# A change to a kernel

A Trainium2 kernel in raw Bass for eight cores. Each change is traced through the code before it is run; then its result is given, and at the end why.

## The inputs

From the reference program:

~~~python
D_MODEL = 1024
BATCH = 8
SEQ = 2048
DEPTH = 2
DEC_BATCH = 128
DEC_SEQ = 8
PAST_LEN = 16384
N_META = 16
D_CONV = D_MODEL
CONV_W = 31
D_POOL = D_MODEL
POOL_WINDOWS = (2, 4, 8, 16)
N_POOL_GROUPS = len(POOL_WINDOWS)
POOL_GC = D_POOL // N_POOL_GROUPS
POOL_MAX = max(POOL_WINDOWS)
D_FF = ((8 * D_MODEL // 3 + 127) // 128) * 128
FFN_CONV_W = 3
D_IN = 2 * D_CONV + D_POOL + 2 * D_MODEL
EPS = 1e-6
def setup_inputs(seed: int = 0) -> dict:
    key = jax.random.key(seed)
    ks = jax.random.split(key, 24)
    f32 = jnp.float32
    nrm = lambda k, shape, s: (jax.random.normal(k, shape, f32) * s)
    return {
        "x_prompt": nrm(ks[0], (BATCH, SEQ, D_MODEL), 1.0),
        "x_sample": nrm(ks[1], (DEC_BATCH, DEC_SEQ, D_MODEL), 1.0),
        "state_conv": nrm(ks[2], (DEPTH, DEC_BATCH, CONV_W - 1, D_CONV), 0.5),
        "state_pool": nrm(ks[3], (DEPTH, DEC_BATCH, POOL_MAX - 1, D_POOL), 1.0),
        "state_ffn": nrm(ks[4], (DEPTH, DEC_BATCH, FFN_CONV_W - 1, 2 * D_FF), 1.0),
        "meta_tokens": nrm(ks[5], (N_META, D_MODEL), 1.0),
        "norm1_g": 1.0 + nrm(ks[6], (DEPTH, D_MODEL), 0.02),
        "w_in": nrm(ks[7], (DEPTH, D_MODEL, D_IN), D_MODEL ** -0.5),
        "conv_dw": nrm(ks[8], (DEPTH, CONV_W, D_CONV), CONV_W ** -0.5),
        "conv_b": nrm(ks[9], (DEPTH, D_CONV), 0.02),
        "ln_g": 1.0 + nrm(ks[10], (DEPTH, D_CONV), 0.02),
        "ln_b": nrm(ks[11], (DEPTH, D_CONV), 0.02),
        "w_conv_out": nrm(ks[12], (DEPTH, D_CONV, D_MODEL), D_CONV ** -0.5),
        "w_pool": nrm(ks[13], (DEPTH, N_POOL_GROUPS, POOL_GC, POOL_GC), POOL_GC ** -0.5),
        "pool_scale": 1.0 + nrm(ks[14], (DEPTH, D_POOL), 0.02),
        "w_out": nrm(ks[15], (DEPTH, D_MODEL, D_MODEL), D_MODEL ** -0.5),
        "norm2_g": 1.0 + nrm(ks[16], (DEPTH, D_MODEL), 0.02),
        "w_up": nrm(ks[17], (DEPTH, D_MODEL, 2 * D_FF), D_MODEL ** -0.5),
        "ffn_dw": nrm(ks[18], (DEPTH, FFN_CONV_W, 2 * D_FF), FFN_CONV_W ** -0.5),
        "w_down": nrm(ks[19], (DEPTH, D_FF, D_MODEL), D_FF ** -0.5),
        "final_g": 1.0 + nrm(ks[20], (D_MODEL,), 0.02),
    }
~~~

## The kernel

This version passes the check below. Parts that the changes do not touch are left out, as marked.

~~~python
import numpy as np
from contextlib import ExitStack
import concourse.bass as bass
import concourse.mybir as mybir
from concourse.bass_utils import run_bass_kernel_spmd
F32 = mybir.dt.float32
BF16 = mybir.dt.bfloat16
AF = mybir.ActivationFunctionType
ALU = mybir.AluOpType
D = 1024
NCH = 8
SEQ = 2048
NMETA = 16
NSEQ = 16
DSEQ = 8
NS = NSEQ * DSEQ
NTOK = NMETA + SEQ + NS
DEPTH = 2
DFF = 2816
NF = 22
# ... lines 21 to 26 stand in the diff
MAXT = 1168
V_N1G, V_CB, V_LNG, V_LNB, V_PS, V_N2G, V_FG = 0, 2, 4, 6, 8, 10, 12
NVEC = 13
class Seg:
    def __init__(self, kind, lo, n, pc):
        self.kind, self.lo, self.n, self.pc = kind, lo, n, pc
class Tile:
    def __init__(self, idx, lo, n, segs):
        self.idx, self.lo, self.n, self.segs = idx, lo, n, segs
class Group:
    def __init__(self, idx, p0, pw, has_s):
        self.idx, self.p0, self.pw, self.has_s = idx, p0, pw, has_s
        self.first, self.last = idx == 0, has_s
        self.tg = pw + (NS if has_s else 0)
        self.tiles = [Tile(i, 512 * i, 512, [Seg("P", 512 * i, 512, 0)]) for i in range(pw // 512)]
        lo = 512 * (pw // 512)
        segs = [Seg("P", lo, pw - lo, 0)] if lo < pw else []
# ... lines 44 to 48 left out
        self.end = self.nt - 1
GROUPS = [Group(0, 0, 1024, False), Group(1, 1024, 1040, True)]
class Sig:
    def __init__(self, handle, name, old, step=1):
        self.sem, self.name, self.step = handle, name, step
        self.at = old.at if old else {}
        self.known, self.count = bool(old), 0
    def hit(self, key):
        self.count += self.step
        self.at[key] = self.count
        return self.sem
class Engine:
    def __init__(self, eng):
        self.e, self.seen = eng, {}
    def wait_ge(self, sig, key):
        v = sig.at[key] if sig.known else sig.at.get(key, 0)
# ... lines 65 to 73 stand in the diff
        self.es = es = ExitStack()
        self.old = old
        di = lambda name, shape: nc.dram_tensor(name, shape, F32, kind="ExternalInput").ap()
        do = lambda name, shape: nc.dram_tensor(name, shape, F32, kind="ExternalOutput").ap()
        a = self.ap = {}
        a["tokens"] = di("tokens", [128, NCH * NTOK])
# ... lines 80 to 96 left out
        a["nfp"] = do("nfp", [DEPTH, 128, 2 * NF * 2])
        a["ncs_old"] = do("ncs_old", [DEPTH, NSEQ, 22, D])
        a["nps_old"] = do("nps_old", [DEPTH, NSEQ, 7, D])
        a["ncs"] = do("ncs", [DEPTH, 128, NCH * NS])
        a["nps"] = do("nps", [DEPTH, 128, NCH * NS])
        a["nfs"] = do("nfs", [DEPTH, 128, 2 * NF * 2 * NSEQ])
# ... lines 103 to 115 stand in the diff
        self.fw = [sb(f"fw{l}", [128, 2 * NF, 3], F32) for l in range(DEPTH)]
        self.hista = [sb(f"hista{l}", [128, NCH, 30]) for l in range(DEPTH)]
        self.histz = [sb(f"histz{l}", [128, NCH, 15]) for l in range(DEPTH)]
        self.histf = [sb(f"histf{l}", [128, 2 * NF, 2]) for l in range(DEPTH)]
        self.sffn = sb("sffn", [128, 2 * NF, 2 * NSEQ])
        self.x = sb("x", [128, NCH, MAXT], F32)
        self.h = sb("h", [128, NCH, MAXT])
        self.sq = [sb(f"sq{i}", [128, 512]) for i in range(3)]
        self.f = [sb(f"f{i}", [128, 512], F32) for i in range(4)]
        self.awid = awid = 30 + 1040 + NSEQ * 38
        with ExitStack() as one:
            self.cs = one.enter_context(nc.sbuf_tensor("cs", [128, NCH, MAXT], BF16))
            with ExitStack() as four:
                self.shift = [four.enter_context(nc.sbuf_tensor("shift0", [128, 4, self.awid], BF16))]
            self.pm = one.enter_context(nc.sbuf_tensor("pm", [128, NCH, MAXT], BF16))
            self.sconv = one.enter_context(nc.sbuf_tensor("sconv", [128, NCH, NSEQ * 30], BF16))
            self.spool = one.enter_context(nc.sbuf_tensor("spool", [128, NCH, NSEQ * 15], BF16))
        self.act = sb("act", [128, NF, MAXT])
        zwid, fwid = 15 + 1040 + NSEQ * 23, 2 + 1040 + NSEQ * 10
        with ExitStack() as two:
            sbt = lambda name, shape, dt=BF16: two.enter_context(nc.sbuf_tensor(name, shape, dt))
            self.vext = [sbt(f"vext{i}", [128, fwid]) for i in range(2)]
            self.gext = [sbt(f"gext{i}", [128, fwid]) for i in range(2)]
# ... lines 139 to 147 stand in the diff
        self.lnB = sb("lnB", [128, MAXT], F32)
        self.lz = [sb("lz0", [128, 512], F32)]
        self.lnrest = sb("lnrest", [128, 4 * awid - 4 * MAXT - 1024])
        with ExitStack() as six:
# ... lines 152 to 158 stand in the diff
        self.aext = [b[:, 3:] for b in self.aful]
        self.lsg = [sb(f"lsg{i}", [128, 512], F32) for i in range(3)]
        self.lz += [sb(f"lz{i}", [128, 512], F32) for i in (1, 2)]
        was = old.s if old else {}
        self.s = {n: Sig(es.enter_context(nc.semaphore(f"s_{n}")), n, was.get(n)) for n in SIGS}
        dma = lambda n: Sig(es.enter_context(nc.semaphore(n)), n, was.get(n), 16)
# ... lines 165 to 171 left out
        self.pool, self.sp = Engine(nc.gpsimd), Engine(nc.sync)
        self.plan = weight_plan(a)
        self.wi = {tag: i for i, (tag, _, _) in enumerate(self.plan)}
        self.bk = old.bk if old else {}
def weight_plan(a):
    plan = []
    for G in GROUPS:
        for l in range(DEPTH):
            g = G.idx
            win, wup, wdn = a["w_in"][l], a["w_up"][l], a["w_down"][l]
# ... lines 182 to 191 stand in the diff
            for q in range(4):
                plan.append((("wo", g, l, q), a["w_out"][l, q], 8))
            for q in range(11):
                plan.append((("uv", g, l, q), wup[q], 8))
                plan.append((("ug", g, l, q), wup[11 + q], 8))
# ... lines 197 to 201 left out
def xcols(G, t):
    lo = NCH * (G.p0 + t.lo)
    return slice(lo, lo + NCH * t.n)
def sview(t, G, H):
    w = H + DSEQ
    return t[:, H + G.pw:H + G.pw + NSEQ * w].rearrange("p (s w) -> p s w", w=w)
def ext(t, G, H, seg, back):
    if seg.kind == "P":
        lo = H + seg.lo - back
        return t[:, lo:lo + seg.n]
    return sview(t, G, H)[:, :, H - back:H - back + DSEQ]
def cols(b, seg):
    v = b[:, seg.pc:seg.pc + seg.n]
    return v if seg.kind == "P" else v.rearrange("p (s t) -> p s t", t=DSEQ)
def tails(G, t, H):
    out = []
    for seg in t.segs if G.last else []:
        if seg.kind == "P":
            lo = max(seg.lo, G.pw - H)
            if seg.lo + seg.n > lo:
                out.append((0, seg.pc + lo - seg.lo, seg.lo + seg.n - lo, lo - (G.pw - H)))
        else:
            out.append((1, seg.pc, seg.n, 0))
    return out
# ... lines 226 to 232 left out
def pe_program(K):
    nc, pe, S, bk = K.nc, K.pe, K.s, K.bk
    freed = {}
    ring = [0]
    def take(name):
        b = ring[0] % NRING
        ring[0] += 1
        bk[name] = b
        return b
# ... lines 242 to 251 left out
    def weight(*tag):
        i = K.wi[tag]
        pe.wait_ge(K.wload[i % NSLOT], i)
        return K.wslot[i % NSLOT]
    def dense(b, w, cc, src, t, sig, key, nkc=8):
        for kc in range(nkc):
            ins = nc.tensor.matmul(K.bank[b][:, 0:t.n], lhsT=w[:, kc, 128 * cc:128 * (cc + 1)], rhs=src[:, kc, t.lo:t.lo + t.n],
                                   start=(kc == 0), stop=(kc == nkc - 1))
        ins.then_inc(S[sig].hit(key), 1)
    pe.wait_ge(S["const"], "all")
    for G in GROUPS:
        g = G.idx
        for l in range(DEPTH):
            norm("n1", G, l)
            def conv(c):
                r, w = K.shift[c % 2], K.dcv[c % 2]
                pe.wait_ge(S["dcv"], (g, l, c))
                for t in G.tiles:
                    i = (g, l, c, t.idx)
                    b = take(("cv",) + i)
                    if b in freed:
                        pe.wait_ge(*freed[b])
                    pe.wait_ge(K.rin[c % 2], (g, l, c))
                    for seg in t.segs:
                        for j in range(CJ):
                            for q in range(4):
                                ins = nc.tensor.matmul(cols(K.bank[b][32 * q:32 * q + 32, :], seg), lhsT=w[:, 4 * j + q, :],
                                                       rhs=ext(r[:, q, :], G, 30, seg, 4 * j), start=(j == 0), stop=(j == CJ - 1))
                    ins.then_inc(S["cv"].hit(i), 1)
                    freed[b] = (S["cs"], i)
            for q in range(4):
                wa, wg = weight("za", g, l, q), weight("zg", g, l, q)
# ... lines 284 to 301 left out
            def ln_sums():
                u = hook[0] - 2
                hook[0] += 1
                if sum_unit(G, u):
                    t, c = sum_unit(G, u)
                    i = (g, l, t.idx, c)
                    if c == 0 and t.idx > 0:
                        pe.wait_ge(S["lna"], (g, l, t.idx - 1))
                    elif c == 0 and "ln" in freed:
                        pe.wait_ge(*freed["ln"])
                        pe.wait_ge(*freed["bank6"])
                    elif c == 0:
                        pe.wait_ge(*freed["bank6"])
                    pe.wait_ge(S["cs"], (g, l, c, t.idx))
                    nc.tensor.matmul(K.bank[6][:, 0:t.n], lhsT=K.onesD[:, :], rhs=K.cs[:, c, t.lo:t.lo + t.n],
                                     start=(c == 0), stop=(c == NCH - 1))
                    pe.wait_ge(S["lsq"], i)
                    nc.tensor.matmul(K.bank[7][:, 0:t.n], lhsT=K.onesD[:, :], rhs=K.sq[sq_slot(K, ("ln",) + i)][:, 0:t.n],
# ... lines 320 to 372 stand in the diff
                for cc in range(2):
                    for t in G.tiles:
                        i = (g, l, 2 * q + cc, t.idx)
                        b = take(("wco",) + i)
                        if b in freed:
                            pe.wait_ge(*freed[b])
                        pe.wait_ge(S["cso"], (g, l, t.idx, NCH - 1))
# ... lines 380 to 386 left out
            for q in range(4):
                wo = weight("wo", g, l, q)
# ... lines 389 to 399 left out
            def gate_conv(f, t):
# ... lines 401 to 407 left out
                for seg in t.segs:
                    for k in range(3):
                        ins = nc.tensor.matmul(cols(K.bank[b], seg), lhsT=K.d3[f % 2][:, k, :], rhs=ext(K.gext[f % 2], G, 2, seg, 2 - k),
# ... lines 411 to 413 left out
            for q in range(11):
                wv, wg = weight("uv", g, l, q), weight("ug", g, l, q)
# ... lines 416 to 451 left out
def act_program(K):
    nc, act, S, bk = K.nc, K.act_e, K.s, K.bk
# ... lines 454 to 487 left out
    for G in GROUPS:
        g = G.idx
        for l in range(DEPTH):
            norm("n1", G, l)
            def conv_out(c):
                for t in G.tiles:
                    i = (g, l, c, t.idx)
                    act.wait_ge(S["cv"], i)
                    nc.scalar.activation(out=K.cs[:, c, t.lo:t.lo + t.n], in_=K.bank[bk.get(("cv",) + i, 0)][:, 0:t.n], func=AF.Identity,
                                         bias=K.vecs[:, c, V_CB + l:V_CB + l + 1]).then_inc(S["cs"].hit(i), 1)
# ... lines 498 to 509 left out
            def ln_work():
                u = hook[0]
                hook[0] += 1
                if sum_unit(G, u):
                    t, c = sum_unit(G, u)
                    act.wait_ge(S["cs"], (g, l, c, t.idx))
                    square(("ln", g, l, t.idx, c), K.cs[:, c, t.lo:t.lo + t.n], t.n, "lsq")
                for t in G.tiles:
                    i = (g, l, t.idx)
                    if u == ab_hook(G, t.idx):
                        act.wait_ge(S["ls"], i + (NCH - 1,))
                        if sds:
                            act.wait_ge(S["rs"], sds[-1])
                        if t.idx > 0:
                            act.wait_ge(S["lna"], (g, l, t.idx - 1))
                        nc.scalar.activation(out=K.f[0][:, 0:t.n], in_=K.bank[6][:, 0:t.n], func=AF.Square).then_inc(S["lm2"].hit(i), 1)
                        act.wait_ge(S["lvar"], i)
                        nc.scalar.activation(out=K.f[0][:, 0:t.n], in_=K.f[1][:, 0:t.n], func=AF.Sqrt,
                                             bias=K.epsc[:, 0:1]).then_inc(S["lsd"].hit(i), 1)
                j = u - apply_hook(G, 0)
                if 0 <= j < NCH * G.nt:
                    ln_apply(j)
            def ln_apply(j):
# ... lines 533 to 535 left out
                if j == 0:
                    act.wait_ge(S["cv"], (g, l, NCH - 1, G.end))
# ... lines 538 to 540 left out
                act.wait_ge(S["lu2"], i)
                u_ = K.f[1 + j % 3]
                gc, bc = K.vecs[:, c, V_LNG + l:V_LNG + l + 1], K.vecs[:, c, V_LNB + l:V_LNB + l + 1]
                nc.scalar.activation(out=K.lsg[k % 3][:, 0:t.n], in_=u_[:, 0:t.n], func=AF.Sigmoid, scale=gc, bias=bc)
                nc.scalar.activation(out=K.lz[k % 3][:, 0:t.n], in_=u_[:, 0:t.n], func=AF.Identity, scale=gc,
                                     bias=bc).then_inc(S["lz"].hit(i), 1)
                lsgs.append((S["cso"], i))
# ... lines 548 to 586 stand in the diff
                        bk[("sg", "b") + i] = s
# ... lines 588 to 593 stand in the diff
                for t in G.tiles:
                    i = (g, l, d, t.idx)
                    act.wait_ge(S["ga"], i)
                    s = sg_take()
                    bk[("sg", "c") + i] = s
                    nc.scalar.activation(out=K.sg[s][:, 0:t.n], in_=K.bank[bk.get(("ga",) + i, 0)][:, 0:t.n],
                                         func=AF.Sigmoid).then_inc(S["sgc"].hit(i), 1)
# ... lines 601 to 617 left out
            for f in range(NF):
                for t in G.tiles:
# ... lines 620 to 625 left out
                    for x, side, fc in ((K.vext[f % 2], "uv", f), (K.gext[f % 2], "ug", NF + f)):
# ... lines 627 to 634 left out
                        for seg in t.segs:
                            ins = nc.scalar.activation(out=ext(x, G, 2, seg, 0), in_=cols(b, seg), func=AF.Copy)
                        ins.then_inc(S["vx" if side == "uv" else "gx"].hit(i), 1)
                        if side == "uv":
# ... lines 639 to 642 left out
                            nc.scalar.activation(out=K.acc[k % 4][:, 0:t.n], in_=b[:, 0:t.n], func=AF.Identity,
                                                 scale=K.fw[l][:, f, 2:3]).then_inc(S["av"].hit(i), 1)
# ... lines 645 to 650 left out
def dve_program(K):
    nc, dve, S, bk = K.nc, K.dve, K.s, K.bk
    def norm(kind, G, l, v):
        for t in G.tiles:
            i = (kind, G.idx, l, t.idx)
            dve.wait_ge(S["sd"], i)
            if hns:
                dve.wait_ge(*hns[-1])
            nc.vector.reciprocal(out=K.f[1][:, 0:t.n], in_=K.f[0][:, 0:t.n]).then_inc(S["rs"].hit(i), 1)
            dve.wait_ge(S["rs"], i)
            for c in range(NCH):
                x = K.x[:, c, t.lo:t.lo + t.n]
                sig, key = ("yf", (G.idx, t.idx, c)) if kind == "fin" else ("hn", i + (c,))
                nc.vector.scalar_tensor_tensor(out=x if kind == "fin" else K.h[:, c, t.lo:t.lo + t.n], in0=x, scalar=K.vecs[:, c, v:v + 1],
                                               in1=K.f[1][:, 0:t.n], op0=ALU.mult, op1=ALU.mult).then_inc(S[sig].hit(key), 1)
            hns.append((S[sig], key))
    def fill(G, buf, H, hist, state, sig, key):
        if G.first:
            ins = nc.vector.memset(buf[:, 0:H], 0.0)
        else:
            ins = nc.vector.tensor_copy(out=buf[:, 0:H], in_=hist)
# ... lines 672 to 684 stand in the diff
            if l == 0:
                for t in G.tiles:
                    dve.wait_ge(K.xin[t.idx], g)
            if G.has_s:
                dve.wait_ge(S["stin"], ("p", l))
# ... lines 690 to 693 left out
            for c in range(NCH):
                ae = K.aext[c % 2]
                if c == 0 and (g, l) != (0, 0):
                    pg, pl_ = (g, l - 1) if l else (g - 1, DEPTH - 1)
                    dve.wait_ge(S["cso"], (pg, pl_, GROUPS[pg].end, NCH - 1))
                if c > 1:
                    dve.wait_ge(S["cv"], (g, l, c - 2, G.end))
# ... lines 701 to 710 left out
                for t in G.tiles:
# ... lines 712 to 717 left out
                    for seg in t.segs:
                        ins = nc.vector.tensor_tensor(out=ext(ae, G, 30, seg, 0), in0=cols(ba, seg), in1=cols(s, seg), op=ALU.mult)
# ... lines 720 to 722 left out
                    nc.vector.tensor_copy(out=K.hista[l][:, c, :], in_=ae[:, G.pw:G.pw + 30]).then_inc(S["sha"].hit((g, l, c)), 1)
            hook = [0]
            def ln_work():
                u = hook[0]
                hook[0] += 1
                for t in G.tiles:
                    i = (g, l, t.idx)
                    if u == ab_hook(G, t.idx):
                        A, B = K.lnA[:, t.lo:t.lo + t.n], K.lnB[:, t.lo:t.lo + t.n]
                        dve.wait_ge(S["lm2"], i)
                        dve.wait_ge(S["ls"], i + (NCH - 1,))
                        dve.wait_ge(*hns[-1])
                        if t.idx > 0:
                            dve.wait_ge(S["lsd"], (g, l, t.idx - 1))
                        nc.vector.tensor_tensor(out=K.f[1][:, 0:t.n], in0=K.bank[7][:, 0:t.n], in1=K.f[0][:, 0:t.n],
                                                op=ALU.subtract).then_inc(S["lvar"].hit(i), 1)
                        dve.wait_ge(S["lsd"], i)
                        nc.vector.reciprocal(out=A, in_=K.f[0][:, 0:t.n]).then_inc(S["lu"].hit(("A",) + i), 1)
                        dve.wait_ge(S["lu"], ("A",) + i)
                        nc.vector.scalar_tensor_tensor(out=B, in0=K.bank[6][:, 0:t.n], scalar=-1.0, in1=A, op0=ALU.mult,
                                                       op1=ALU.mult).then_inc(S["lna"].hit(i), 1)
                j = u - apply_hook(G, 0)
                if 0 <= j < NCH * G.nt:
                    t, c = G.tiles[j // NCH], j % NCH
                    i = (g, l, t.idx, c)
                    dve.wait_ge(S["lna"], (g, l, t.idx))
                    if j >= 3:
                        t3, c3 = G.tiles[(j - 3) // NCH], (j - 3) % NCH
                        dve.wait_ge(S["lz"], (g, l, t3.idx, c3))
                    elif j == 0:
                        dve.wait_ge(S["lna"], (g, l, G.end))
                    u_ = K.f[1 + j % 3]
                    nc.vector.tensor_tensor(out=u_[:, 0:t.n], in0=K.cs[:, c, t.lo:t.lo + t.n], in1=K.lnA[:, t.lo:t.lo + t.n],
                                            op=ALU.mult).then_inc(S["lu"].hit(i), 1)
                    dve.wait_ge(S["lu"], i)
                    nc.vector.tensor_tensor(out=u_[:, 0:t.n], in0=u_[:, 0:t.n], in1=K.lnB[:, t.lo:t.lo + t.n],
                                            op=ALU.add).then_inc(S["lu2"].hit(i), 1)
                j -= 2
                if 0 <= j < NCH * G.nt:
                    t, c = G.tiles[j // NCH], j % NCH
                    i = (g, l, t.idx, c)
                    k = bk.get(("ls",) + i, 0)
# ... lines 765 to 808 stand in the diff
                        nc.vector.scalar_tensor_tensor(out=K.pm[:, d, t.lo:t.lo + t.n], in0=K.bank[bk.get(("wp",) + i, 0)][:, 0:t.n],
                                                       scalar=K.vecs[:, d, V_PS + l:V_PS + l + 1],
                                                       in1=K.sg[bk.get(("sg", "b") + i, 0)][:, 0:t.n], op0=ALU.mult,
                                                       op1=ALU.mult).then_inc(S["pm"].hit(i), 1)
            while hook[0] < apply_hook(G, NCH * G.nt) + 2:
                ln_work()
            for d in range(NCH):
                for t in G.tiles:
                    i = (g, l, d, t.idx)
                    dve.wait_ge(S["wco"], i)
                    dve.wait_ge(S["sgc"], i)
                    s, pm = K.sg[bk.get(("sg", "c") + i, 0)][:, 0:t.n], K.pm[:, d, t.lo:t.lo + t.n]
                    nc.vector.tensor_tensor(out=s, in0=K.bank[bk.get(("wco",) + i, 0)][:, 0:t.n], in1=s, op=ALU.mult).then_inc(S["gam"].hit(i), 1)
                    dve.wait_ge(S["gam"], i)
                    dve.wait_ge(S["pm"], i)
                    nc.vector.tensor_tensor(out=pm, in0=s, in1=pm, op=ALU.add).then_inc(S["gat"].hit(i), 1)
# ... lines 825 to 829 left out
                    nc.vector.tensor_tensor(out=x, in0=K.bank[bk.get(("wo",) + i, 0)][:, 0:t.n], in1=x, op=ALU.add).then_inc(S["xo"].hit(i), 1)
# ... lines 831 to 843 left out
            for f in range(NF):
# ... lines 845 to 858 left out
                for t in G.tiles:
# ... lines 860 to 863 left out
                    for k, sig in ((1, "vt1"), (0, "vt")):
                        for seg in t.segs:
                            ins = nc.vector.scalar_tensor_tensor(out=cols(a, seg), in0=ext(ve, G, 2, seg, 2 - k), scalar=K.fw[l][:, f, k:k + 1],
                                                                 in1=cols(a, seg), op0=ALU.mult, op1=ALU.add)
                        ins.then_inc(S[sig].hit(i), 1)
                        if k == 1:
                            dve.wait_ge(S["vt1"], i)
# ... lines 871 to 873 left out
                if not G.last:
                    dve.wait_ge(S["vx"], (g, l, f, G.end))
                    dve.wait_ge(S["gx"], (g, l, f, G.end))
                    nc.vector.tensor_copy(out=K.histf[l][:, f, :], in_=ve[:, G.pw:G.pw + 2])
                    nc.vector.tensor_copy(out=K.histf[l][:, NF + f, :], in_=ge[:, G.pw:G.pw + 2]).then_inc(S["shf"].hit((g, l, f)), 1)
            gate(*late)
            for d in range(NCH):
                for t in G.tiles:
                    i = (g, l, d, t.idx)
                    x = K.x[:, d, t.lo:t.lo + t.n]
                    dve.wait_ge(S["dn"], i)
# ... lines 885 to 891 stand in the diff
    P_.memset(K.ident[:], 0.0).then_inc(S["const"].hit("zero"), 1)
    pool.wait_ge(S["const"], "zero")
    P_.affine_select(out=K.ident[:], in_=K.ident[:], pattern=[[-1, 128]], compare_op=ALU.not_equal, fill=1.0, base=0,
                     channel_multiplier=1).then_inc(S["const"].hit("ident"), 1)
    pool.wait_ge(S["const"], "ident")
    P_.tensor_copy(out=K.identb[:], in_=K.ident[:])
# ... lines 898 to 911 stand in the diff
        if i >= NSLOT:
            kind, g, l, q = K.plan[i - NSLOT][0][0:4]
            pool.wait_ge(S[kind], (g, l, 2 * q + 1, GROUPS[g].end))
        P_.dma_start(out=K.wslot[i % NSLOT][:, 0:nkc, :].rearrange("p c n -> p (c n)"),
                     in_=src[:, 0:256 * nkc]).then_inc(K.wload[i % NSLOT].hit(i), 16)
    for i, (tag, _, _) in enumerate(K.plan):
        kind, g, l, q = tag[0:4]
        if i == 2:
            pool.wait_ge(K.xin[0], 0)
        if (kind, q) == ("zg", 1) and GROUPS[g].has_s:
            pg, pl_ = (g, l - 1) if l else (g - 1, DEPTH - 1)
            if pg >= 0:
                pool.wait_ge(S["dn"], (pg, pl_, NCH - 1, GROUPS[pg].end))
            P_.dma_start(out=K.sconv[:].rearrange("p c n -> p (c n)"), in_=K.ap["state_conv"][l]).then_inc(S["stin"].hit(("c", l)), 16)
            P_.dma_start(out=K.spool[:].rearrange("p c n -> p (c n)"), in_=K.ap["state_pool"][l]).then_inc(S["stin"].hit(("p", l)), 16)
            P_.dma_start(out=K.sffn[:].rearrange("p c n -> p (c n)"), in_=K.ap["state_ffn"][l]).then_inc(S["sfin"].hit(l), 16)
        load_weight(i)
def sp_program(K):
    nc, sp, S, a = K.nc, K.sp, K.s, K.ap
# ... lines 931 to 943 left out
    for G in GROUPS:
# ... lines 945 to 949 left out
        for l in range(DEPTH):
            if G.first:
                sp.wait_ge(S["glu"], (g, l, 0, G.end))
                nc.sync.dma_start(out=a["ncs_old"][l], in_=a["old_conv"][l]).then_inc(S["scopy"].hit(("c", l)), 16)
                nc.sync.dma_start(out=a["nps_old"][l], in_=a["old_pool"][l]).then_inc(S["scopy"].hit(("p", l)), 16)
            for c in range(NCH):
                if c > 1:
                    sp.wait_ge(S["cv"], (g, l, c - 2, G.end))
                sp.wait_ge(S["fha"], (g, l, c))
                sp.wait_ge(S["glu"], (g, l, c, G.end))
                for q in range(4):
                    for sh in range(4):
                        nc.sync.dma_start(out=K.shift[c % 2][32 * sh:32 * sh + 32, q, 0:wid],
                                          in_=K.aful[c % 2][32 * q:32 * q + 32, 3 - sh:3 - sh + wid]).then_inc(K.rin[c % 2].hit((g, l, c)), 16)
# ... lines 964 to 970 stand in the diff
                nc.sync.dma_start(out=a["nfp"][l], in_=v3(K.tailF[0][:])).then_inc(S["fout"].hit(("nfp", l)), 16)
                nc.sync.dma_start(out=a["nfs"][l], in_=v3(K.tailF[1][:])).then_inc(S["fout"].hit(("nfs", l)), 16)
        for t in G.tiles:
            sp.wait_ge(S["yf"], (g, t.idx, NCH - 1))
            nc.sync.dma_start(out=a["y"][:, xcols(G, t)].rearrange("p (c n) -> p c n", n=t.n), in_=K.x[:, :, t.lo:t.lo + t.n]
                              ).then_inc(K.yout[t.idx].hit(g), 16)
    sp.wait_ge(S["scopy"], ("p", DEPTH - 1))
    sp.wait_ge(S["mout"], ("nps", DEPTH - 1))
    sp.wait_ge(S["fout"], ("nfs", DEPTH - 1))
    for t in GROUPS[-1].tiles:
        sp.wait_ge(K.yout[t.idx], GROUPS[-1].idx)
def emit(old=None):
# ... lines 983 to 989 stand in the diff
    K.es.close()
    return K
def build():
    return emit(emit(None)).nc
def kernel(x_prompt, x_sample, state_conv, state_pool, state_ffn, meta_tokens,
# ... lines 995 to 1011 left out
    vecs = np.stack([norm1_g[0], norm1_g[1], conv_b[0], conv_b[1], ln_g[0], ln_g[1], ln_b[0], ln_b[1],
# ... lines 1013 to 1015 left out
    wp = f(w_pool).reshape(DEPTH, 4, 2, 128, 256).transpose(0, 1, 3, 2, 4).reshape(DEPTH, 4, 128, 512)
# ... lines 1017 to 1021 left out
    tiles = [(G.p0 + t.lo, t.n) for G in GROUPS for t in G.tiles]
    xp, xs, sc, sp, sf, mt = f(x_prompt), f(x_sample), f(state_conv), f(state_pool), f(state_ffn), f(meta_tokens)
# ... lines 1024 to 1050 left out
~~~

## The check

Each version is built for the chip and then run in the instruction-level simulator with its race detector on. The run must end, and the outputs must be finite and agree with the reference within bounds. A version can fail by a data race, a semaphore race, a deadlock, NaN or inf, wrong values, a read of memory that it has not written, or a refusal by the build. The simulator fills memory that was never written with NaN and refuses most reads of bytes that still belong to an earlier tile.

## Change 1, to the kernel above

~~~diff
--- before.py
+++ after.py
@@ -21,6 +21,7 @@
 CW = 31
 CJ = 8
 PWIN = (2, 4, 8, 16)
+PSTEPS = (("z", 3), ("z", 2), ("g", 3), ("z", 1), ("g", 2), ("z", 0), ("g", 1), ("g", 0))
 EPS = 1e-6
 NSLOT = 6
 NRING = 6
@@ -65,9 +66,9 @@
         if v > self.seen.get(sig.name, 0):
             self.e.wait_ge(sig.sem, v)
             self.seen[sig.name] = v
-SIGS = ("const zsq za zg cv zp pc wp gb wco ga wo ls uv ug gc dn "
-        "sq sd sga cs zx pb sgb sgc lsq lm2 lsd lz av gx vx gl "
-        "rs hn fha sha glu fhz shz lvar lna lu lu2 cso et pbf pm gat xo mask dcv d3 fhf shf vt1 vt am xd yf gam").split()
+SIGS = ("const zsq za zg cv zp wp gb wco ga wo ls uv ug gc dn "
+        "sq sd sga cs zx sgb sgc lsq lm2 lsd lz av gx vx gl "
+        "rs hn fha sha glu fhz shz lvar lna lu lu2 cso et pb ps pm gat xo mask dcv d3 fhf shf vt1 vt am xd yf gam").split()
 class P:
     def __init__(self, old=None):
         self.nc = nc = bass.Bass("TRN2", target_bir_lowering=False)
@@ -103,13 +104,11 @@
         sb = lambda name, shape, dt=BF16: es.enter_context(nc.sbuf_tensor(name, shape, dt))
         self.bank = [es.enter_context(nc.psum_tensor(f"bank{i}", [128, 512], F32)) for i in range(8)]
         self.wslot = [sb(f"wslot{i}", [128, 8, 256]) for i in range(NSLOT)]
-        self.ident = sb("ident", [128, 128], F32)
         self.identb = sb("identb", [128, 128])
         self.onesD = sb("onesD", [128, 128])
         self.epsc = sb("epsc", [128, 1], F32)
-        self.pd = [[sb(f"pd{g}{i}", [128, 128]) for i in range(2)] for g in range(4)]
         self.rr = [sb(f"rr{g}", [128, 16], F32) for g in range(4)]
-        self.rm1 = [sb(f"rm1{g}", [128, 16], F32) for g in range(4)]
+        self.wsum = [sb(f"wsum{i}", [128, 528], F32) for i in range(2)]
         self.vecs = sb("vecs", [128, NCH, NVEC], F32)
         self.cw = [sb(f"cw{l}", [128, NCH, CJ * 4], F32) for l in range(DEPTH)]
         self.mask = sb("mask", [128, 32])
@@ -139,9 +138,11 @@
             self.acc = [sbt(f"acc{i}", [128, 512], F32) for i in range(4)]
             self.gl = [sbt(f"gl{i}", [128, 512], F32) for i in range(3)]
             self.d3 = [sbt(f"dg{i}", [128, 3, 128]) for i in range(2)]
-        self.zext = [sb(f"zext{i}", [128, zwid]) for i in range(2)]
+        self.zext = [sb(f"zext{i}", [128, zwid]) for i in range(4)]
         self.pbuf = sb("pbuf", [128, 2, MAXT])
         self.sg = [sb(f"sg{i}", [128, 512], F32) for i in range(3)]
+        with ExitStack() as zero:
+            self.ident = zero.enter_context(nc.sbuf_tensor("ident", [128, 128], F32))
         with ExitStack() as five:
             self.shift.append(five.enter_context(nc.sbuf_tensor("shift1", [128, 4, awid], BF16)))
         self.lnA = sb("lnA", [128, MAXT], F32)
@@ -152,7 +153,7 @@
             self.tailF = [six.enter_context(nc.sbuf_tensor(f"tailF{i}", [128, 2 * NF, n], F32)) for i, n in enumerate((2, 2 * NSEQ))]
         self.tailA = [sb(f"tailA{i}", [128, NCH, n], F32) for i, n in enumerate((30, NS))]
         self.tailP = [sb(f"tailP{i}", [128, NCH, n], F32) for i, n in enumerate((15, NS))]
-        self.et = [sb(f"et{i}", [128, 16], F32) for i in range(2)]
+        self.et = [sb("et0", [128, 16], F32)]
         with ExitStack() as three:
             self.aful = [three.enter_context(nc.sbuf_tensor(f"aext{i}", [128, 3 + awid], BF16)) for i in range(2)]
             self.dcv = [three.enter_context(nc.sbuf_tensor(f"dcv{i}", [128, CJ * 4, 32], BF16)) for i in range(2)]
@@ -182,10 +183,12 @@
             for q in range(4):
                 plan.append((("za", g, l, q), win[q], 8))
                 plan.append((("zg", g, l, q), win[4 + q], 8))
-            for q in range(4):
-                plan.append((("zp", g, l, q), win[8 + q], 8))
-                plan.append((("wp", g, l, q), a["w_pool"][l, q], 2))
-                plan.append((("gb", g, l, q), win[16 + q], 8))
+            for step, q in PSTEPS:
+                if step == "z":
+                    plan.append((("zp", g, l, q), win[8 + q], 8))
+                else:
+                    plan.append((("gb", g, l, q), win[16 + q], 8))
+                    plan.append((("wp", g, l, q), a["w_pool"][l, q], 2))
             for q in range(4):
                 plan.append((("wco", g, l, q), a["w_conv_out"][l, q], 8))
                 plan.append((("ga", g, l, q), win[12 + q], 8))
@@ -320,53 +323,38 @@
                                      start=(c == 0), stop=(c == NCH - 1)).then_inc(S["ls"].hit(i), 1)
                     if t.idx == G.end and c == NCH - 1:
                         freed["ln"] = freed["bank6"] = (S["lna"], (g, l, t.idx))
-            for q in range(4):
-                win = PWIN[q]
-                wz = weight("zp", g, l, q)
+            for step, q in PSTEPS:
+                if step == "z":
+                    wz = weight("zp", g, l, q)
+                    for cc in range(2):
+                        for t in G.tiles:
+                            i = (g, l, 2 * q + cc, t.idx)
+                            b = take(("zp",) + i)
+                            if b in freed:
+                                pe.wait_ge(*freed[b])
+                            dense(b, wz, cc, K.h, t, "zp", i)
+                            freed[b] = (S["zx"], i)
+                            ln_sums()
+                    if q == 3:
+                        conv(NCH - 1)
+                    continue
+                wg, wp = weight("gb", g, l, q), weight("wp", g, l, q)
                 for cc in range(2):
                     for t in G.tiles:
                         i = (g, l, 2 * q + cc, t.idx)
-                        b = take(("zp",) + i)
+                        b = take(("gb",) + i)
                         if b in freed:
                             pe.wait_ge(*freed[b])
-                        dense(b, wz, cc, K.h, t, "zp", i)
-                        freed[b] = (S["zx"], i)
+                        dense(b, wg, cc, K.h, t, "gb", i)
+                        freed[b] = (S["sgb"], i)
                         ln_sums()
-                if q == 0:
-                    conv(NCH - 1)
-                for cc in range(2):
-                    pe.wait_ge(S["fhz"], (g, l, 2 * q + cc))
-                    for t in G.tiles:
-                        i = (g, l, 2 * q + cc, t.idx)
-                        b = take(("pc",) + i)
-                        if b in freed:
-                            pe.wait_ge(*freed[b])
-                        pe.wait_ge(S["zx"], i)
-                        for seg in t.segs:
-                            for j in range(win):
-                                ins = nc.tensor.matmul(cols(K.bank[b], seg), lhsT=K.pd[q][0 if j == 0 else 1][:, :],
-                                                       rhs=ext(K.zext[cc], G, 15, seg, j), start=(j == 0), stop=(j == win - 1))
-                        ins.then_inc(S["pc"].hit(i), 1)
-                        freed[b] = (S["pbf"], i) if G.first and t.idx == 0 else (S["pb"], i)
-                        ln_sums()
-                wp, wg = weight("wp", g, l, q), weight("gb", g, l, q)
-                for cc in range(2):
-                    for t in G.tiles:
-                        i = (g, l, 2 * q + cc, t.idx)
                         b = take(("wp",) + i)
                         if b in freed:
                             pe.wait_ge(*freed[b])
                         for c2 in range(2):
                             pe.wait_ge(S["pb"], (g, l, 2 * q + c2, t.idx))
-                            if G.first and t.idx == 0:
-                                pe.wait_ge(S["pbf"], (g, l, 2 * q + c2, t.idx))
                         dense(b, wp, cc, K.pbuf, t, "wp", i, nkc=2)
                         freed[b] = (S["pm"], i)
-                        b = take(("gb",) + i)
-                        if b in freed:
-                            pe.wait_ge(*freed[b])
-                        dense(b, wg, cc, K.h, t, "gb", i)
-                        freed[b] = (S["sgb"], i)
                         ln_sums()
             for q in range(4):
                 wc, wg = weight("wco", g, l, q), weight("ga", g, l, q)
@@ -548,39 +536,25 @@
             if G.last and l > 0:
                 act.wait_ge(S["mout"], ("nps", l - 1))
                 act.wait_ge(S["fout"], ("nfs", l - 1))
-            for q in range(4):
+            for step, q in PSTEPS:
                 for cc in range(2):
                     for t in G.tiles:
                         c = 2 * q + cc
                         i = (g, l, c, t.idx)
                         ln_work()
-                        act.wait_ge(S["zp"], i)
-                        bz = K.bank[bk.get(("zp",) + i, 0)]
-                        if q > 0:
-                            act.wait_ge(S["pc"], (g, l, c - 2, G.end))
-                            if not G.last:
-                                act.wait_ge(S["shz"], (g, l, c - 2))
-                            if G.first:
-                                act.wait_ge(S["pbf"], (g, l, c - 2, 0))
-                        for kind, pl, m, tl in tails(G, t, 15):
-                            nc.scalar.activation(out=K.tailP[kind][:, c, tl:tl + m], in_=bz[:, pl:pl + m], func=AF.Copy)
-                        for seg in t.segs:
-                            ins = nc.scalar.activation(out=ext(K.zext[cc], G, 15, seg, 0), in_=cols(bz, seg), func=AF.Copy)
-                        ins.then_inc(S["zx"].hit(i), 1)
-                if q == 0:
-                    conv_out(NCH - 1)
-                for cc in range(2):
-                    for t in G.tiles:
-                        i = (g, l, 2 * q + cc, t.idx)
-                        ln_work()
-                        act.wait_ge(S["pc"], i)
-                        if q > 0:
-                            act.wait_ge(S["wp"], (g, l, 2 * q - 1, t.idx))
-                        nc.scalar.activation(out=K.pbuf[:, cc, t.lo:t.lo + t.n], in_=K.bank[bk.get(("pc",) + i, 0)][:, 0:t.n],
-                                             func=AF.Copy).then_inc(S["pb"].hit(i), 1)
-                for cc in range(2):
-                    for t in G.tiles:
-                        i = (g, l, 2 * q + cc, t.idx)
+                        if step == "z":
+                            act.wait_ge(S["zp"], i)
+                            bz = K.bank[bk.get(("zp",) + i, 0)]
+                            if q < 2:
+                                act.wait_ge(S["pb"], (g, l, c + 4, G.end))
+                                if not G.last:
+                                    act.wait_ge(S["shz"], (g, l, c + 4))
+                            for kind, pl, m, tl in tails(G, t, 15):
+                                nc.scalar.activation(out=K.tailP[kind][:, c, tl:tl + m], in_=bz[:, pl:pl + m], func=AF.Copy)
+                            for seg in t.segs:
+                                ins = nc.scalar.activation(out=ext(K.zext[c % 4], G, 15, seg, 0), in_=cols(bz, seg), func=AF.Copy)
+                            ins.then_inc(S["zx"].hit(i), 1)
+                            continue
                         ln_work()
                         act.wait_ge(S["gb"], i)
                         s = sg_take()
@@ -588,6 +562,8 @@
                         nc.scalar.activation(out=K.sg[s][:, 0:t.n], in_=K.bank[bk.get(("gb",) + i, 0)][:, 0:t.n],
                                              func=AF.Sigmoid).then_inc(S["sgb"].hit(i), 1)
                         sgs.append((S["pm"], i))
+                if (step, q) == ("z", 3):
+                    conv_out(NCH - 1)
             while hook[0] < apply_hook(G, NCH * G.nt):
                 ln_work()
             for d in range(NCH):
@@ -672,13 +648,17 @@
         if G.has_s:
             ins = nc.vector.tensor_copy(out=sview(buf, G, H)[:, :, 0:H], in_=state.rearrange("p (s r) -> p s r", r=H))
         ins.then_inc(S[sig].hit(key), 1)
-    hns = []
+    hns, wsums = [], []
     dve.wait_ge(S["const"], "all")
     for q in range(4):
         ins = nc.vector.tensor_copy(out=K.mask[32 * q:32 * q + 32, :], in_=K.ident[32 * q:32 * q + 32, 32 * q:32 * q + 32])
     ins.then_inc(S["mask"].hit("all"), 1)
     dve.wait_ge(S["mask"], "all")
     dve.wait_ge(S["pin"], "all")
+    for d in range(NCH):
+        ps = K.vecs[:, d, V_PS:V_PS + DEPTH]
+        nc.vector.tensor_scalar(out=ps, in0=ps, scalar1=1.0 / PWIN[d // 2], scalar2=None, op0=ALU.mult).then_inc(S["et"].hit(("scale", d)), 1)
+    dve.wait_ge(S["et"], ("scale", NCH - 1))
     for G in GROUPS:
         g = G.idx
         for l in range(DEPTH):
@@ -765,44 +745,87 @@
                     dve.wait_ge(S["lz"], i)
                     nc.vector.tensor_tensor(out=K.cs[:, c, t.lo:t.lo + t.n], in0=K.lz[k][:, 0:t.n], in1=K.lsg[k][:, 0:t.n],
                                             op=ALU.mult).then_inc(S["cso"].hit(i), 1)
-            for q in range(4):
-                for cc in range(2):
-                    c = 2 * q + cc
-                    if q > 0:
-                        dve.wait_ge(S["pc"], (g, l, c - 2, G.end))
-                        if not G.last:
-                            dve.wait_ge(S["shz"], (g, l, c - 2))
-                        if G.first:
-                            dve.wait_ge(S["pbf"], (g, l, c - 2, 0))
-                    if g > 0:
-                        dve.wait_ge(S["shz"], (g - 1, l, c))
-                    fill(G, K.zext[cc], 15, K.histz[l][:, c, :], K.spool[:, c, :], "fhz", (g, l, c))
-                    for t in G.tiles:
-                        ln_work()
-                    if not G.last:
-                        dve.wait_ge(S["zx"], (g, l, c, G.end))
-                        nc.vector.tensor_copy(out=K.histz[l][:, c, :], in_=K.zext[cc][:, G.pw:G.pw + 15]).then_inc(S["shz"].hit((g, l, c)), 1)
+            def window(q, cc, t):
+                i, win = (g, l, 2 * q + cc, t.idx), PWIN[q]
+                z = K.zext[(2 * q + cc) % 4]
+                dve.wait_ge(S["zx"], i)
+                dve.wait_ge(S["fhz"], (g, l, 2 * q + cc))
+                if t.idx > 0:
+                    dve.wait_ge(S["zx"], (g, l, 2 * q + cc, t.idx - 1))
+                if q < 3:
+                    dve.wait_ge(S["wp"], (g, l, 2 * q + 3, t.idx))
+                for seg in t.segs:
+                    out = cols(K.pbuf[:, cc, t.lo:t.lo + t.n], seg)
+                    if win == 2:
+                        ins = nc.vector.tensor_tensor(out=out, in0=ext(z, G, 15, seg, 1), in1=ext(z, G, 15, seg, 0), op=ALU.subtract)
+                        continue
+                    if wsums:
+                        dve.wait_ge(*wsums[-1])
+                    src, step, n = z, 1, 0
+                    while step < win:
+                        early = win - 2 * step
+                        dst = K.wsum[n % 2]
+                        if seg.kind == "P":
+                            o = dst[:, 0:seg.n + early]
+                            if step == 1:
+                                a, b = (z[:, 15 + seg.lo - early - k:15 + seg.lo + seg.n - k] for k in (0, 1))
+                            else:
+                                a, b = src[:, step:step + seg.n + early], src[:, 0:seg.n + early]
+                        else:
+                            w = DSEQ + early
+                            o = dst[:, 0:NSEQ * w].rearrange("p (s w) -> p s w", w=w)
+                            if step == 1:
+                                a, b = (sview(z, G, 15)[:, :, 15 - early - k:23 - k] for k in (0, 1))
+                            else:
+                                v = src[:, 0:NSEQ * (w + step)].rearrange("p (s w) -> p s w", w=w + step)
+                                a, b = v[:, :, step:step + w], v[:, :, 0:w]
+                        key = i + (seg.kind, step)
+                        nc.vector.tensor_tensor(out=o, in0=a, in1=b, op=ALU.add).then_inc(S["ps"].hit(key), 1)
+                        dve.wait_ge(S["ps"], key)
+                        src, step, n = dst, 2 * step, n + 1
+                    total = src[:, 0:seg.n] if seg.kind == "P" else src[:, 0:NS].rearrange("p (s w) -> p s w", w=DSEQ)
+                    ins = nc.vector.scalar_tensor_tensor(out=out, in0=ext(z, G, 15, seg, 0), scalar=-float(win), in1=total, op0=ALU.mult,
+                                                         op1=ALU.add)
+                    if seg is not t.segs[-1]:
+                        ins.then_inc(S["ps"].hit(i + (seg.kind, "out")), 1)
+                        wsums.append((S["ps"], i + (seg.kind, "out")))
+                if G.first and t.idx == 0:
+                    ins.then_inc(S["et"].hit(i), 1)
+                    dve.wait_ge(S["et"], i)
+                    if win == 2:
+                        ins = nc.vector.memset(K.pbuf[:, cc, 0:1], 0.0)
+                    else:
+                        nc.vector.tensor_tensor(out=K.et[0][:, 0:15], in0=total[:, 0:15], in1=K.rr[q][:, 0:15],
+                                                op=ALU.mult).then_inc(S["et"].hit(i + ("m",)), 1)
+                        dve.wait_ge(S["et"], i + ("m",))
+                        ins = nc.vector.scalar_tensor_tensor(out=K.pbuf[:, cc, 0:15], in0=z[:, 15:30], scalar=-float(win), in1=K.et[0][:, 0:15],
+                                                             op0=ALU.mult, op1=ALU.add)
+                ins.then_inc(S["pb"].hit(i), 1)
+                wsums.append((S["pb"], i))
+            for step, q in PSTEPS:
+                if step == "z":
+                    for cc in range(2):
+                        c = 2 * q + cc
+                        if q < 2 and not G.last:
+                            dve.wait_ge(S["shz"], (g, l, c + 4))
+                        if g > 0:
+                            dve.wait_ge(S["shz"], (g - 1, l, c))
+                        fill(G, K.zext[c % 4], 15, K.histz[l][:, c, :], K.spool[:, c, :], "fhz", (g, l, c))
+                        for t in G.tiles:
+                            ln_work()
+                    continue
                 for cc in range(2):
                     for t in G.tiles:
-                        i = (g, l, 2 * q + cc, t.idx)
-                        ln_work()
-                        if G.first and t.idx == 0:
-                            dve.wait_ge(S["zx"], i)
-                            dve.wait_ge(S["pc"], i)
-                            dve.wait_ge(S["pb"], i)
-                            if pbfs:
-                                dve.wait_ge(S["pbf"], pbfs[-1])
-                            nc.vector.tensor_tensor(out=K.et[0][:, 0:15], in0=K.zext[cc][:, 15:30], in1=K.rm1[q][:, 0:15], op=ALU.mult)
-                            nc.vector.tensor_tensor(out=K.et[1][:, 0:15], in0=K.bank[bk.get(("pc",) + i, 0)][:, 0:15], in1=K.rr[q][:, 0:15],
-                                                    op=ALU.mult).then_inc(S["et"].hit(i), 1)
-                            dve.wait_ge(S["et"], i)
-                            nc.vector.tensor_tensor(out=K.pbuf[:, cc, 0:15], in0=K.et[0][:, 0:15], in1=K.et[1][:, 0:15],
-                                                    op=ALU.add).then_inc(S["pbf"].hit(i), 1)
-                            pbfs.append(i)
+                        window(q, cc, t)
+                    if not G.last:
+                        c = 2 * q + cc
+                        dve.wait_ge(S["zx"], (g, l, c, G.end))
+                        nc.vector.tensor_copy(out=K.histz[l][:, c, :], in_=K.zext[c % 4][:, G.pw:G.pw + 15]).then_inc(S["shz"].hit((g, l, c)), 1)
                 for cc in range(2):
                     for t in G.tiles:
                         d = 2 * q + cc
                         i = (g, l, d, t.idx)
+                        ln_work()
                         ln_work()
                         dve.wait_ge(S["wp"], i)
                         dve.wait_ge(S["sgb"], i)
@@ -885,7 +908,6 @@
                     nc.vector.tensor_tensor(out=x, in0=K.bank[bk.get(("dn",) + i, 0)][:, 0:t.n], in1=x, op=ALU.add).then_inc(S["xd"].hit(i), 1)
             dve.wait_ge(S["xd"], (g, l, NCH - 1, G.end))
         norm("fin", G, 0, V_FG)
-pbfs = []
 def pool_program(K):
     nc, pool, S = K.nc, K.pool, K.s
     P_ = nc.gpsimd
@@ -898,14 +920,10 @@
     P_.memset(K.onesD[:], 1.0 / D)
     P_.memset(K.epsc[:], EPS)
     for g, win in enumerate(PWIN):
-        P_.tensor_scalar(out=K.pd[g][0][:], in0=K.ident[:], scalar1=1.0 / win - 1.0, scalar2=None, op0=ALU.mult)
-        P_.tensor_scalar(out=K.pd[g][1][:], in0=K.ident[:], scalar1=1.0 / win, scalar2=None, op0=ALU.mult)
-        P_.memset(K.rr[g][:], 1.0)
-        P_.memset(K.rm1[g][:], 0.0).then_inc(S["const"].hit(("r", g)), 1)
+        P_.memset(K.rr[g][:], 1.0).then_inc(S["const"].hit(("r", g)), 1)
         pool.wait_ge(S["const"], ("r", g))
         for t in range(win - 1):
             P_.memset(K.rr[g][:, t:t + 1], float(win) / (t + 1))
-            P_.memset(K.rm1[g][:, t:t + 1], float(win) / (t + 1) - 1.0)
     P_.memset(K.epsc[:], EPS).then_inc(S["const"].hit("all"), 1)
     def load_weight(i):
         tag, src, nkc = K.plan[i]
@@ -964,7 +982,7 @@
             if G.last:
                 nc.sync.dma_start(out=a["ncp"][l], in_=v3(K.tailA[0][:])).then_inc(S["mout"].hit(("ncp", l)), 16)
                 nc.sync.dma_start(out=a["ncs"][l], in_=v3(K.tailA[1][:])).then_inc(S["mout"].hit(("ncs", l)), 16)
-                sp.wait_ge(S["zx"], (g, l, NCH - 1, G.end))
+                sp.wait_ge(S["zx"], (g, l, 1, G.end))
                 nc.sync.dma_start(out=a["npp"][l], in_=v3(K.tailP[0][:])).then_inc(S["mout"].hit(("npp", l)), 16)
                 nc.sync.dma_start(out=a["nps"][l], in_=v3(K.tailP[1][:])).then_inc(S["mout"].hit(("nps", l)), 16)
                 sp.wait_ge(S["gx"], (g, l, NF - 1, G.end))
@@ -983,7 +1001,6 @@
     K = P(old)
     pe_program(K)
     act_program(K)
-    pbfs.clear()
     dve_program(K)
     pool_program(K)
     sp_program(K)
~~~

### Trace

1. The diff in order.
 - `PSTEPS` is added. `SIGS` drops pc and pbf, adds ps, and moves pb to the DVE names.
 - `ident` becomes a short-lived tensor just ahead of `shift1`. `pd` and `rm1` go, `wsum` (2 x 528 fp32) comes, `zext` goes from 2 to 4 buffers, and `et` becomes one buffer.
 - `weight_plan` and the PE loop follow `PSTEPS`; the pooling matmuls go.
 - ACT writes `zext[c % 4]` and no longer writes `pbuf`.
 - DVE scales V_PS by 1/win and computes windows into `pbuf`.
 - Pool setup shrinks. SP waits for `zx` of channel 1.

2. Space. Bytes per partition:
 - `wslot` through `mask`: 24576+256+256+4+256+4224+416+2048+64 = 32100.
 - `fw` through `f`: 1056+960+480+352+2816+37376+18688+3072+8192 = 72992, giving 105092.
 - `act` is 51392 and covers the `one` block (48896), giving 156484.
 - `zext` 4 x 2846 = 11384, `pbuf` 4672, `sg` 6144, then `shift1` or its replacements 13424: 192108. The `two` block (25488) lies inside this.
 - Tails 9632, `et0` 64, then `aful` and `dcv` 6724+4096 = 10820: 212624.

 The usable space is about 208 KiB. Rounding each tensor up to 32 bytes adds about 208 (epsc 28, fw 32, histz 32, histf 32, zext 8, lnrest 16, aful 60), giving 212832. It fits only barely; a coarser rounding would not fit, so some risk stays.

3. Does early release of `ident` hurt? Its 512 bytes coincide with the starts of `shift1` and `lnA`. Its printed readers are the Pool `affine_select` and the Pool copy to `identb`, before `const` "all", and the DVE mask copies after it. `shift1` is first written by SP after `fha` (0,0,1), which DVE signals after the mask. The lines building `d3` are left out; `identb` is still there for them. Nothing printed reads `ident` late.

4. The larger `zext` moves `pbuf` and `sg` against `vext`, `gext`, `acc`, `gl` and `d3`. Can FFN data meet pool data? `acc0` now overlaps `zext3` and `pbuf`, `gl` overlaps `sg`, and `d3` overlaps `lnA`. Pool readers end at `pm`, and `sg` is last read before `gat`. The FFN's ACT writes follow `xo` and the second norm. In the other direction, fills and `zx` follow `dve.wait_ge(S["xd"], ...)` and the next norm. All pairs are separated by that chain.

5. Weights. The plan per step gives zp, or gb then wp; PE calls `weight("zp")`, or `weight("gb")` then `weight("wp")`. The order is equal: zp3, zp2, gb3, wp3, zp1, and so on. Reuse at i-6 waits for channel 2q+1 of that kind, the last signalled inside that weight's use. Closed.

6. `zext` reuse. The steps z3, z2, g3, z1, g2, z0, g1, g0 use slots 2/3, 0/1, then 2/3 for z1 and 0/1 for z0. ACT at z1, c=2, waits `pb` (g,l,6,end) and, outside the last group, `shz` (g,l,6). Both come from DVE's g3 step. For z0, c=0, it waits on channel 4. DVE's fill for z1 follows its g3 `pm` work, whose `wp` wait implies `pb` of channels 6 and 7, so its own reads are over even in the last group where no `shz` wait is made. Across layers the `pb`, `wp`, `pm`, norm chain orders z3 after the old readers.

7. `window` arithmetic, win=16, P tile 0, n=512. Step 1: early 14, operands z[1:527] and z[0:526], 526 columns in `wsum0`. Step 2: early 12, 524 columns in `wsum1`. Step 4: early 8, 520 in `wsum0`. Step 8: early 0, src[8:520] plus src[0:512] in `wsum1`. Each step waits on its own `ps` increment, so both read-after-write and slot reuse are covered. For the sample segment, step 1 has w=22, 352 columns; step 2 reads rows of 22 and writes 20; the end is 8. Everything fits 528.

8. Values. `out = total - win*z`, and V_PS is multiplied by 1/win, once per channel and both layers, before any use: the result is (mean - z) times the scale. For win=2, z[-1]-z[0] equals the two-term sum minus 2z. At the sequence start, total times win/(t+1) minus win*z gives the short mean; `rr` stays 1.0 from column win-1 to 14. For win=2 column 0 becomes 0, which is right. The `et` wait orders the overwrite of the first columns, and `pb` is incremented only after it.

9. Reads in `window`: it waits `zx` of its tile, `fhz`, and `zx` of tile idx-1 for the carried 15 columns. For q<3, `wp` (2q+3) protects `pbuf` since both cc products read both halves; for q=3 the previous layer's `pm` waits did that. The next window's `wsum` writes wait `wsums[-1]`. When two segments share a tile the P one has its own `ps` "out" signal. The removed `pbf` waits guarded only `et` and `pbuf`; `et[0]` is now reused after `pb`.

10. Do the hooks still pair? Each z iteration runs one on PE, ACT and DVE; each g iteration runs two on each. Totals stay 3 per (q, cc, tile). With g starting at hook a, PE runs a+2k after gb and a+2k+1 after wp; DVE runs both before `pm` k and ACT both before `sgb` k.
 - PE at hook p waiting on DVE hook p+1: for p=a+2k, that DVE hook follows `pm` k-1, whose wp is issued. For p=a+2k+1, it follows `pm` k, also issued.
 - The old g loop needed the same distance of at most one.
 - The bodies of `ab_hook` and `sum_unit` are left out.
 - Windows run ahead of all hooks in their step, on z data two steps old (g0: three), so wp does not wait on a later hook.
 - Bank ring: gb and wp of k-3 are freed by `sgb` and `pm` of k-3, reached before k.

 No cycle shows.

11. Engines and signals. `pb` and `ps` are incremented by DVE only. Windows read SBUF only, starting at partition 0, so the two inputs share a quadrant, as the Trainium skill's VectorE page asks. No DVE read of a pooling bank remains. SP's `zx` (g,l,1,end) is the last `zx` increment of that layer, so `tailP` is full; ACT's next write waits `mout`.

12. Weighing: the riskiest access is ACT's z1 write into slots still needed by the g3 windows, closed by `act.wait_ge(S["pb"], (g, l, c + 4, G.end))`. The remaining doubts are the space, which fits only barely, and the unseen hook functions. No failure was established, so the forecast is that it passes.

Verdict before the run: it passes the check (chance of passing: 79 in 100).

### Result

The version passed the check. It also gave the right result on a Trainium2 chip.

## Why change 1 passed

A near version failed with a data race:

~~~text
RaceCondition: Single-core race (core 0)
WRITE(wsum0) without proper synchronization with prior op READ(wsum0) which is DVE instruction #127, but this WRITE is only synchronized with DVE instructions through #126.
Prior Instruction I-21079 : DVE TensorScalarPtr out=[dt.bfloat16@pbuf_set+512:[[2336, 128], [1, 512]]] in=[dt.bfloat16@zext0_set+527:[[1423, 128], [1, 512]], -8, dt.float32@wsum0_set:[[528, 128], [1, 512]]] op0=AluOpType.mult reverse0=False op1=AluOpType.add reverse1=False apply_transpose=False is_tensor_scalar_addr=False is_scalar_tensor_tensor=True is_tensor_tensor_scan=False negate_second_output=False  update:S[s_pb]++1
[cut]
~~~

From that version to this one:

~~~diff
--- before.py
+++ after.py
@@ -761,5 +761,5 @@
                         continue
                     if wsums:
-                        dve.wait_ge(S["ps"], wsums[-1])
+                        dve.wait_ge(*wsums[-1])
                     src, step, n = z, 1, 0
                     while step < win:
@@ -787,5 +787,7 @@
                     ins = nc.vector.scalar_tensor_tensor(out=out, in0=ext(z, G, 15, seg, 0), scalar=-float(win), in1=total, op0=ALU.mult,
                                                          op1=ALU.add)
-                    wsums.append(key)
+                    if seg is not t.segs[-1]:
+                        ins.then_inc(S["ps"].hit(i + (seg.kind, "out")), 1)
+                        wsums.append((S["ps"], i + (seg.kind, "out")))
                 if G.first and t.idx == 0:
                     ins.then_inc(S["et"].hit(i), 1)
@@ -800,4 +802,5 @@
                                                              op0=ALU.mult, op1=ALU.add)
                 ins.then_inc(S["pb"].hit(i), 1)
+                wsums.append((S["pb"], i))
             for step, q in PSTEPS:
                 if step == "z":
~~~

The change could most easily have broken where one window's first add writes `wsum0`. The previous window may still be reading its sum there. For win 8 the adds go to `wsum0`, `wsum1`, `wsum0`, so the closing `scalar_tensor_tensor` reads `wsum0`, which is also the next window's first destination.

Here that read carries its own signal. It is `ins.then_inc(S["pb"].hit(i), 1)`, or the "out" `ps` increment when another segment follows. In the first tile the later correction carries `pb`, after an `et` wait. `wsums` records the signal, and `dve.wait_ge(*wsums[-1])` meets it before the next first add.

The near version appended `key`, the `ps` count of the last add. The message shows exactly that gap: the prior READ is #127, with scalar -8, input `wsum0_set` and update `s_pb`, while the WRITE is synchronized only through #126. #126 is likely the last add, and the WRITE likely channel 5's first add.

Win 16 ends in `wsum1`. The next `wsum0` write therefore needs only the last add, which `key` did cover.

The rule comes from the message: the wait must cover the last reader. The Trainium skill likewise denies that the Vector engine's drain alone fences same-engine data, but its measured cases are read-after-write. The near version on a chip: not run.

The trace in hindsight. Step 9 decided it: it named `wsums[-1]` and the P segment's "out" signal.

Step 9 is false in "guarded only `et` and `pbuf`". The removed `pbf` waits also stood before ACT's and DVE's `zext` rewrites, and `freed[b] = (S["pbf"], i)` guarded a PSUM bank. ACT's new `pb` waits, and the `wp` waits that DVE makes in the g step before its fills, cover `zext`, and the pc banks are gone.

Step 10 is false in "two steps old (g0: three)": by `PSTEPS`, g3 and g0 are two steps after their z, g2 and g1 three.

Step 10 also rested on the left-out `ab_hook` and `sum_unit`, and step 2 on a guessed 32-byte rounding. The result settles both doubts: the build had space, and no deadlock arose.

To carry over. When chained adds alternate between two scratch buffers, find for each chain length which buffer the final read uses, and check that the next chain's wait covers that read and not only the last add.
